# A change to a kernel

A Trainium2 kernel in raw Bass. Each change is traced through the code before it is run; then its result is given, and at the end why.

## The inputs

From the reference program:

~~~python
D_MODEL = 1024
BATCH = 1
SEQ = 512
DEPTH = 2
MEM_LEN = 256
EPS = 1e-6
POS_OFFSET_MAX = 1024
N_GROUPS_MIX = 4
GROUP_W = 256
D_MIX = N_GROUPS_MIX * GROUP_W
MLA_HEADS = 4
MLA_Q_RANK = 256
MLA_KV_RANK = 128
MLA_NOPE = 64
MLA_ROPE = 32
MLA_QK_DIM = MLA_NOPE + MLA_ROPE
MLA_V = GROUP_W // MLA_HEADS
ROPE_THETA = 10000.0
Q_BLOCK = 128
POOL_WINDOWS = (2, 4, 8, 16)
POOL_GROUP = GROUP_W // len(POOL_WINDOWS)
SWA_HEADS = 4
SWA_KV_HEADS = 2
SWA_HEAD_DIM = GROUP_W // SWA_HEADS
SWA_WINDOW = 128
CONV_W = 3
CONV_CH = GROUP_W
A_COLS = MLA_Q_RANK + MLA_KV_RANK + MLA_ROPE
B_COLS = GROUP_W
C_COLS = (SWA_HEADS + 2 * SWA_KV_HEADS) * SWA_HEAD_DIM
D_COLS = 3 * CONV_CH
IN_COLS = A_COLS + B_COLS + C_COLS + D_COLS
XA_HEADS = 4
XA_HEAD_DIM = 64
N_EXPERT_GROUPS = 4
EXPERTS_PER_GROUP = 8
N_EXPERTS = N_EXPERT_GROUPS * EXPERTS_PER_GROUP
TOP_K = 2
D_EXPERT = 256
MOE_BLOCK = 256
kernel_name = "hybrid_parallel_heads_mla_pool_swa_conv_hmoe"
~~~

The reference program's inputs, by name, type and shape:

~~~text
x: float32 [1, 512, 1024]
mem: float32 [1, 256, 1024]
positions: int32 [1, 512]
norm_mix: float32 [2, 1024]
w_in: float32 [2, 1024, 1952]
mla_g_cq: float32 [2, 256]
mla_w_uq: float32 [2, 256, 384]
mla_g_ckv: float32 [2, 128]
mla_w_ukv: float32 [2, 128, 512]
mla_g_q: float32 [2, 96]
mla_g_k: float32 [2, 96]
pool_w: float32 [2, 4, 64, 64]
pool_scale: float32 [2, 256]
swa_g_q: float32 [2, 64]
swa_g_k: float32 [2, 64]
swa_sinks: float32 [2, 4]
conv_w: float32 [2, 3, 256]
conv_b: float32 [2, 256]
mix_out_norm: float32 [2, 1024]
w_mix_out: float32 [2, 1024, 1024]
norm_xa: float32 [2, 1024]
norm_mem: float32 [2, 1024]
xa_w_q: float32 [2, 1024, 256]
xa_w_kv: float32 [2, 1024, 512]
xa_g_q: float32 [2, 64]
xa_g_k: float32 [2, 64]
xa_w_o: float32 [2, 256, 1024]
norm_ffn: float32 [2, 1024]
w_group: float32 [2, 1024, 4]
b_group: float32 [2, 4]
w_expert: float32 [2, 1024, 32]
b_expert: float32 [2, 32]
w_gate: float32 [2, 32, 1024, 256]
w_up: float32 [2, 32, 1024, 256]
w_down: float32 [2, 32, 256, 1024]
~~~

## The kernel

This version passes the check below. Parts that the changes do not touch are left out, as marked.

~~~python
from contextlib import ExitStack
import concourse.bass as bass
from concourse import mybir
import math
import numpy as np
ALU = mybir.AluOpType
ACT = mybir.ActivationFunctionType
F32 = mybir.dt.float32
F32R = mybir.dt.float32r
BF16 = mybir.dt.bfloat16
I32 = mybir.dt.int32
AX_X = mybir.AxisListType.X
P = 128
SEQ = 512
D = 1024
DEPTH = 2
KD = D // P
NT = SEQ // P
MEM = 256
NM = MEM // P
EPS = 1e-6
GW = 256
HD = 64
QK = 96
# ... lines 25 to 33 left out
NG = 4
NE = 32
EPG = NE // NG
FF = 256
SLOTS = 64
# ... lines 39 to 55 left out
        self.full = [0] * 8
# ... lines 57 to 59 left out
    def use(self, name, bank, frees=1):
# ... lines 61 to 159 left out
def moe_plan():
# ... lines 161 to 175 left out
            b.use(("down", p, h), 6 + h, frees=2)
    for n in range(8):
# ... lines 178 to 185 stand in the diff
    max_ready=24, p_ready=24, pn_ready=24, x_updated=2 * NT, qx_copied=NT,
    qx_reduced=NT, qx_ready=NT, qxT_ready=NT, oTx_ready=2, xhi_ready=NT, xlo_ready=1,
    M_ready=1, exp_arg=1, exp_done=1, route_ready=1, layer_done=1,
# ... lines 189 to 193 left out
def build(nc, a, out):
# ... lines 195 to 199 left out
    with ctx:
        base = 16512
        def at(name, shape, dt, offset):
            return nc.alloc_sbuf_tensor_at(name, shape, dt, offset=base + offset)
# ... lines 204 to 209 stand in the diff
        qkA = at("qkA", [P, NT, 8, QK], F32, o + 16384)
        sqO = at("sqO", [P, 2, SEQ], F32, o + 16384)
# ... lines 212 to 216 left out
        w_uq = at("w_uq", [P, 2, 4 * QK], F32, o + 14336)
        w_ukv = at("w_ukv", [P, 512], F32, o + 17408)
# ... lines 219 to 224 left out
        X = at("X", [P, NT, D], F32, o)
# ... lines 226 to 233 left out
        ring1 = at("ring1", [P, KD, 544], F32, o)
        xlo = at("xlo", [P, NT, D], F32R, o)
# ... lines 236 to 243 stand in the diff
        qTx = at("qTx", [P, 2, SEQ], F32, o + 6144)
        oTx = at("oTx", [P, 2, SEQ], F32, o + 10240)
        yhi = at("yhi", [P, 2, D], F32R, o)
# ... lines 247 to 249 left out
        xn = at("xn", [P, 2, D], F32, o)
        cqT = at("cqT", [P, 3, SEQ], F32, o)
        sqC = at("sqC", [P, 2, 384], F32, o + 8192)
# ... lines 253 to 292 left out
        vX = small("vX", [P, NM, GW])
        gains = small("gains", [P, 4, KD])
# ... lines 295 to 304 left out
        b_rt = small("b_rt", [P, 36])
        stat = small("stat", [P, 32])
        rsq_h = small("rsq_h", [P, 32])
        rsq_t = small("rsq_t", [P, 32])
        ssq_x = small("ssq_x", [P, NT])
        rstd_x = small("rstd_x", [P, NT])
# ... lines 311 to 316 left out
        mem_s = small("mem_s", [P, 2, NM])
# ... lines 318 to 331 left out
        ps = ctx.enter_context(nc.psum_tensor("ps", [P, 8, 512], F32))
        S = {n: ctx.enter_context(nc.semaphore(n)) for n in (*LAYER_COUNTS, *MOE_COUNTS)}
        bank_full = [ctx.enter_context(nc.semaphore(f"bank_full{i}")) for i in range(8)]
        bank_free = [ctx.enter_context(nc.semaphore(f"bank_free{i}")) for i in range(8)]
        moe_full = [ctx.enter_context(nc.semaphore(f"moe_full{i}")) for i in range(8)]
        moe_free = [ctx.enter_context(nc.semaphore(f"moe_free{i}")) for i in range(8)]
        ring_in = [ctx.enter_context(nc.semaphore(f"ring_in{i}")) for i in range(2)]
# ... lines 339 to 345 stand in the diff
        OVF_PE, OVF_ACT, OVF_DVE = 7, 2, 8
        def done(l, name, n):
            return l * LAYER_COUNTS[name] + n
        def mdone(lb, name, n):
            return lb * MOE_COUNTS[name] + n
        def full(eng, l, name):
            bank, n, _ = dense.job[name]
            eng.wait_ge(bank_full[bank], l * dense.full[bank] + n)
            return ps[:, bank, :]
# ... lines 355 to 362 left out
        def freed(name):
            return bank_free[dense.job[name][0]]
        def mfreed(name):
            return moe_free[moe.job[name][0]]
        def wait_apart(eng, semaphore, value):
            eng.wait_ge(semaphore, value)
            eng.sem_inc(waited, 1)
        x_d = a["x"].rearrange("b (t p) d -> p (b t) d", p=P)
        out_d = out.rearrange("b (t p) d -> p (b t) d", p=P)
        mem_d = a["mem"].rearrange("b (t p) d -> p (b t) d", p=P)
        pos_d = a["positions"].rearrange("b (t p) -> p (b t)", p=P)
        def lay(name, l):
            return a[name][bass.ds(l, 1)]
# ... lines 376 to 378 left out
        wu_d = a["w_up"].rearrange("l e (p c) n -> (l e) p (c n)", c=KD)
        wd_d = a["w_down"].rearrange("l e (p c) n -> (l e) p (c n)", c=2)
        def expert(w, e):
# ... lines 382 to 388 stand in the diff
            eng.wait_ge(ring_in[1], (l * RING1_DMAS + n) * 16)
# ... lines 390 to 396 stand in the diff
                wait_apart(sp, bank_full[bank], l * dense.full[bank] + n)
            def load_mix(ring, q, l, n):
                w = lay("w_mix_out", l)[:, :, n * 512:(n + 1) * 512]
                def rows(r0, k):
                    return w[:, r0:r0 + k * P, :].rearrange("l (c p) n -> p (l c) n", p=P)
                sp.dma_start(ring[:, 0:2, 0:512], rows(GW, 2)).then_inc(ring_in[q], 16)
                sp.dma_start(ring[:, 2:4, 0:512], rows(3 * GW, 2)).then_inc(ring_in[q], 16)
# ... lines 404 to 408 left out
            def load_pair(l, pair_of_layer, ps_):
                for j in range(2):
                    s = 2 * ps_ + j
                    e = l * NE + pair_of_layer * 2 + j
                    flat = wgu[s][:].rearrange("p u c n -> p u (c n)")
                    sp.dma_start(flat[:, 0, :], expert(wg_d, e)).then_inc(slot_in[s], 16)
# ... lines 415 to 431 stand in the diff
                read(l, ("A", 2))
# ... lines 433 to 446 left out
                for p in range(2, PPB):
                    sp.wait_ge(slots_read[p % 2], l * 8 + 1 + p // 2)
                    load_pair(l, p, p % 2)
                with sp.Fori(1, BATCHES) as b:
# ... lines 451 to 457 stand in the diff
                    wait_apart(sp, slots_read[0], l * 8 + 8 + 1)
                    with sp.Fori(0, n_ovf) as q:
                        e = sp.value_load(ovf[0:1, bass.ds(q + 2, 1)], min_val=0, max_val=NE - 1)
# ... lines 461 to 468 left out
            sp.wait_ge(S["layer_done"], DEPTH + 1)
            sp.dma_start(out_d, X[:]).then_inc(x_out, 16)
            sp.wait_ge(x_out, 16)
        @block.gpsimd
        def _(pool):
            pool.dma_start(pos_i[:], pos_d, allow_slow_non_contiguous=True).then_inc(pos_in, 16)
# ... lines 475 to 503 left out
            pool.nop().then_inc(init_pool, 1)
            n_dma = 0
            def load(dst, src):
                nonlocal n_dma
                n_dma += 1
# ... lines 509 to 523 stand in the diff
                    load(g_qk[0:NOPE, i:i + 1], g[:, 0:NOPE].rearrange("l p -> p l"))
                for i, name in enumerate(("swa_g_q", "swa_g_k", "xa_g_q", "xa_g_k")):
# ... lines 526 to 538 left out
                for half in range(2):
                    load(g_out[half * HALF:(half + 1) * HALF, 6:8],
                         g[:, 2 * GW + half * P:2 * GW + (half + 1) * P].rearrange("l (c p) -> p (l c)", p=HALF))
                load(w_rt[:, :, 0:NG], cols("w_group", l, 0, NG))
# ... lines 543 to 548 stand in the diff
            def copy(dst, src, scale=1.0):
                return nc.scalar.activation(dst, src, ACT.Copy, scale=scale)
            def square(dst, src, **kw):
# ... lines 552 to 567 stand in the diff
                        kind, pair, t, nk = list_[n]
                        u = first + n
# ... lines 570 to 573 left out
                        for h in range(2):
                            bank = full(act, l, ("S", list_[n], h))
                            nc.scalar.activation(Pr[:, n % 4, h, 0:L], bank[:, 0:L], ACT.Exp,
                                                 bias=neg_max[:, n % 4, h:h + 1],
                                                 accum_out=den[:, n % 4, h:h + 1]
                                                 ).then_inc(freed(("S", list_[n], h)), 1)
# ... lines 580 to 582 left out
                        act.nop().then_inc(S["p_ready"], 1)
                    if 2 <= n <= len(list_) + 1:
                        nk = list_[n - 2][3]
                        bank = full(act, l, ("T", list_[n - 2], 0))
                        copy(PT[:, n % 2, 0, 0:nk * P], bank[:, 0:nk * P]
                             ).then_inc(freed(("T", list_[n - 2], 0)), 1)
                    if 3 <= n <= len(list_) + 2 and list_[n - 3][2] == NT - 1:
                        kind, pair = list_[n - 3][:2]
                        bank = full(act, l, ("O", kind, pair))
                        if kind == "xa":
                            copy(oTx[:, pair], bank).then_inc(freed(("O", kind, pair)), 1)
                            act.drain()
                            act.nop().then_inc(S["oTx_ready"], 1)
                        else:
                            if kind == "mla":
                                full(act, l, ("stY", stat_of(("swa", pair))))
                            square(sqO[:, pair], bank).then_inc(freed(("O", kind, pair)), 1)
                            act.drain()
# ... lines 601 to 629 stand in the diff
                        act.wait_ge(S["uC_reduced"], done(l, "uC_reduced", t - 1))
                    bank = full(act, l, ("uC", t, 0))
                    copy(kr[:, t], bank[:, 0:ROPE])
                    square(sqC[:, t % 2, 0:ROPE], bank[:, 0:ROPE], accum_out=ssq_kr[:, t:t + 1])
                    act.drain()
                    copy(qkC[:, t, 0:GW].rearrange("p (g k d) -> p k g d", g=2, k=2),
                         bank[:, ROPE:ROPE + GW].rearrange("p (k g d) -> p k g d", g=2, k=2)
                         ).then_inc(freed(("uC", t, 0)), 1)
                    bank = full(act, l, ("uC", t, 1))
                    copy(vC[:, t], bank[:, P:2 * P])
                    copy(qkC[:, t, GW:], bank[:, 0:P]).then_inc(freed(("uC", t, 1)), 1)
# ... lines 641 to 643 left out
                    act.nop().then_inc(S["uC_copied"], 1)
                for i in range(NM):
                    bank = full(act, l, ("kxT", i))
                    copy(kTx[:, :, i * P:(i + 1) * P], bank[:, 0:2 * P].rearrange("p (c m) -> p c m", c=2),
                         scale=g_qk[:, 5:6]).then_inc(freed(("kxT", i)), 1)
                    act.drain()
                    act.nop().then_inc(S["xa_kv_ready"], 1)
                act.wait_ge(S["uC_reduced"], done(l, "uC_reduced", NT))
                for m in range(3):
                    bank = full(act, l, ("A", m))
                    square(sqA[:, m], bank).then_inc(freed(("A", m)), 1)
                    act.drain()
                    act.nop().then_inc(S["sqA_ready"], 1)
                full(act, l, ("stA",))
                for m in range(2):
# ... lines 659 to 662 left out
                    copy(U0[:, 16:528], bank).then_inc(freed(("B", m)), 1)
                    act.drain()
                    act.nop().then_inc(S["u_ready"], 1)
                act.wait_ge(S["sA_ready"], done(l, "sA_ready", 1))
                for t in range(NT):
# ... lines 668 to 670 left out
                    copy(qkA[:, t, 0:4], bank[:, 0:384].rearrange("p (h d) -> p h d", h=4), scale=sA[:, t, 0:1]).then_inc(freed(("qA", t)), 1)
# ... lines 672 to 674 left out
                    copy(vA[:, t].rearrange("p (h d) -> p h d", h=4), kv[:, :, 1, :],
                         scale=sA[:, t, 1:2]).then_inc(freed(("kvA", t)), 1)
# ... lines 677 to 680 left out
                    act.nop().then_inc(S["qkA_copied"], 1)
                for t in range(NT):
                    bank = full(act, l, ("cT", t))
                    copy(qTC[:, :, t * P:(t + 1) * P], bank[:, 0:2 * P].rearrange("p (c m) -> p c m", c=2),
                         scale=g_qk[:, 2:3]).then_inc(freed(("cT", t)), 1)
                    act.drain()
                    act.nop().then_inc(S["cT_ready"], 1)
                def gate_copy(i, name):
# ... lines 689 to 691 left out
                    copy(U0[:, 0:SEQ], bank).then_inc(freed(name), 1)
                    act.drain()
                    act.nop().then_inc(S["c_ready"], 1)
                def pool_square(m):
# ... lines 696 to 698 left out
                    square(sqY[:, 0:SEQ], bank, scale=pool_s[:, m:m + 1]).then_inc(freed(("pool", m)), 1)
                    act.drain()
                    act.nop().then_inc(S["sqY_ready"], 1)
                def conv_square(m):
# ... lines 703 to 706 left out
                    act.nop().then_inc(S["sqY_ready"], 1)
                def query_transposed(t):
                    bank = full(act, l, ("qAT", t))
                    copy(qTA[0:QK, :, t * P:(t + 1) * P], bank[0:QK].rearrange("p (h m) -> p h m", h=4),
                         scale=g_qk[0:QK, 0:1]).then_inc(freed(("qAT", t)), 1)
                    act.drain()
                    act.nop().then_inc(S["qkAT_ready"], 1)
# ... lines 714 to 722 left out
                query_transposed(3)
                conv_square(0)
# ... lines 725 to 740 stand in the diff
                    bank = full(act, l, ("qxT", t))
                    copy(qTx[:, :, t * P:(t + 1) * P], bank[:, 0:2 * P].rearrange("p (c m) -> p c m", c=2),
                         scale=g_qk[:, 4:5]).then_inc(freed(("qxT", t)), 1)
                    act.drain()
# ... lines 745 to 754 stand in the diff
                nc.scalar.activation(rt[:, 11, 0:NT], rt[:, 11, 0:NT], ACT.Exp)
                act.drain()
                act.nop().then_inc(S["exp_done"], 1)
                with act.Fori(0, BATCHES) as b:
                    lb = l * BATCHES + b
                    for c in range(0, KD, 2):
                        bank = mfull(act, lb, ("gather", c))
                        copy(xgT[:, c], bank, scale=gains[:, 2, c:c + 1]).then_inc(mfreed(("gather", c)), 1)
                        act.drain()
                        act.nop().then_inc(S["xg_ready"], 1)
                    for p in range(PPB):
                        bank = mfull(act, lb, ("GT", p))
                        copy(Wt[:, p % 2], bank).then_inc(mfreed(("GT", p)), 1)
                        act.drain()
                        act.nop().then_inc(S["Wt_ready"], 1)
# ... lines 770 to 774 left out
                        act.nop().then_inc(S["silu_ready"], 1)
# ... lines 776 to 779 left out
                        act.nop().then_inc(S["hhT_ready"], 1)
                        for h in range(2):
                            bank = mfull(act, lb, ("down", p, h))
                            if p == 0 and h == 0:
                                act.wait_ge(S["ws_ready"], mdone(lb, "ws_ready", 1))
                            copy(yhi[:, p % 2, h * 512:(h + 1) * 512], bank, scale=ws[:, p:p + 1]
# ... lines 786 to 792 stand in the diff
                    with act.Fori(0, n_ovf) as q:
# ... lines 794 to 798 left out
                        copy(yhi[0:SLOTS, 0].rearrange("p (h n) -> p h n", h=2), ps[0:SLOTS, 6:8, :],
                             scale=wsq[0:SLOTS]).then_inc(ovf_act, 1)
        @block.vector
        def _(dve):
            tt, ts, stt = nc.vector.tensor_tensor, nc.vector.tensor_scalar, nc.vector.scalar_tensor_tensor
            def signal(name):
                dve.drain()
                dve.nop().then_inc(S[name], 1)
            def mean_eps(dst, src, n):
                ts(dst, src, 1.0 / n, EPS, ALU.mult, ALU.add)
            def rsqrt(dst, v, n):
                h, w = rsq_h[:, 0:n], rsq_t[:, 0:n]
                dve.drain()
                ts(h, v, -0.5, None, ALU.mult)
                ts(dst.bitcast(I32), v.bitcast(I32), 1, None, ALU.logical_shift_right)
                dve.drain()
                ts(dst.bitcast(I32), dst.bitcast(I32), -1.0, RSQRT_MAGIC, ALU.mult, ALU.add)
                for _ in range(3):
                    dve.drain()
                    tt(w, dst, dst, ALU.mult)
                    dve.drain()
                    tt(w, w, h, ALU.mult)
                    dve.drain()
                    stt(dst, w, 1.5, dst, ALU.add, ALU.mult)
                dve.drain()
# ... lines 824 to 826 left out
            def transposed(l, s, t, gain):
                for h in range(2):
                    bank = full(dve, l, ("xT", s, t, h))
                    g = gains[:, gain, 4 * h:4 * h + 4].unsqueeze(2).to_broadcast([P, 4, P])
# ... lines 831 to 840 stand in the diff
                    if n < len(list_):
# ... lines 842 to 868 left out
                    if 2 <= n <= len(list_) + 1:
                        nk = list_[n - 2][3]
                        bank = full(dve, l, ("T", list_[n - 2], 1))
                        nc.vector.tensor_copy(PT[:, n % 2, 1, 0:nk * P], bank[:, 0:nk * P]
                                              ).then_inc(freed(("T", list_[n - 2], 1)), 1)
                    if 3 <= n <= len(list_) + 2 and list_[n - 3][2] == NT - 1 and list_[n - 3][0] != "xa":
# ... lines 875 to 877 left out
                        ts(yT[:, c], bank, g_out[:, c:c + 1], None, ALU.mult).then_inc(freed(("O", kind2, pair2)), 1)
# ... lines 879 to 881 left out
            def evacuate_stat(l, c):
                bank = full(dve, l, ("stY", c))
                nc.vector.tensor_copy(ssqY[:, c], bank[:, 0:NT]).then_inc(freed(("stY", c)), 1)
            def argmax_first(vals, n, m, oh, tmp):
# ... lines 886 to 893 left out
                tt(oh, io, rt[:, 15, 0:NT].unsqueeze(2).to_broadcast([P, NT, n]), ALU.is_equal)
                dve.drain()
# ... lines 896 to 902 stand in the diff
            posf = rope0[:, 3, 0, 0:NT]
# ... lines 904 to 927 left out
            dve.nop().then_inc(rope_arg, 1)
# ... lines 929 to 932 left out
            ts(past[:, 0:7], iota[:, 1:8], float(SLOTS), None, ALU.mult)
            nc.vector.memset(ovf_f[:], 0.0)
            dve.drain()
# ... lines 936 to 950 stand in the diff
                        g = gains[:, 3, 4 * h:4 * h + 4].unsqueeze(2).to_broadcast([P, 4, P])
# ... lines 952 to 957 stand in the diff
                    g1 = g_rope[:, i, 0:16].unsqueeze(1).to_broadcast([P, NT, 16])
                    g2 = g_rope[:, i, 16:32].unsqueeze(1).to_broadcast([P, NT, 16])
                    tt(table[:, :, 0, 0:16], cossin[:, 0], g1, ALU.mult)
# ... lines 961 to 968 stand in the diff
                                            sqC[:, i, 0:GW].rearrange("p (h d) -> p h d", h=4), AX_X, ALU.add)
# ... lines 970 to 975 stand in the diff
                    tt(knx[:, i].rearrange("p (h d) -> p h d", h=4), bank[:, 0:GW].rearrange("p (h d) -> p h d", h=4),
                       r, ALU.mult).then_inc(freed(("kvx", i)), 1)
                    signal("kx_ready")
# ... lines 979 to 1010 left out
                for m in range(3):
                    bank = emptied(dve, l, ("A", m))
                    ts(cqT[:, m], bank, g_cq[:, m:m + 1], None, ALU.mult).then_inc(freed(("A", m)), 1)
# ... lines 1014 to 1018 left out
                ts(st[:, :, 1], v[:, :, 1], 1.0 / KVR, EPS, ALU.mult, ALU.add).then_inc(freed(("stA",)), 1)
                rsqrt(flat(sA), stat[:, 0:8], 8)
                signal("sA_ready")
                for m in range(2):
# ... lines 1023 to 1040 left out
                    dve.nop().then_inc(S["u_free"], 1)
                    dve.nop().then_inc(S["pooled_ready"], 1)
# ... lines 1043 to 1049 left out
                for t in range(NT):
                    bank = emptied(dve, l, ("cT", t))
                    ts(kTC[:, t * P:(t + 1) * P], bank[:, 2 * P:3 * P], g_qk[:, 3:4], None,
                       ALU.mult).then_inc(freed(("cT", t)), 1)
# ... lines 1054 to 1070 left out
                def conv_in(i, name):
# ... lines 1072 to 1074 left out
                    tt(U1[:, 2:514], bank, U0[:, 0:SEQ], ALU.mult).then_inc(freed(name), 1)
# ... lines 1076 to 1083 left out
                def conv_gate(i, name):
                    bank = full(dve, l, name)
                    tt(U2[:, 0:SEQ], bank, U2[:, 0:SEQ], ALU.mult).then_inc(freed(name), 1)
# ... lines 1087 to 1089 left out
                def pool_out(m):
                    bank = emptied(dve, l, ("pool", m))
                    ts(yT[:, m], bank, pool_s[:, 2 + m:3 + m], None, ALU.mult).then_inc(freed(("pool", m)), 1)
                    signal("yT_ready")
                def key_transposed(t):
                    bank = full(dve, l, ("kAT", t))
                    ts(kTA[0:QK, :, t * P:(t + 1) * P], bank[0:QK].rearrange("p (h m) -> p h m", h=4),
                       g_qk[0:QK, 1:2], None, ALU.mult).then_inc(freed(("kAT", t)), 1)
# ... lines 1098 to 1119 left out
                for t in range(NT):
                    for g in range(NG):
                        for h in range(2):
                            bank = full(dve, l, ("mix", t, g, h))
                            xh = X[:, t, h * 512:(h + 1) * 512]
                            stt(xh, bank, rstdY[:, g, t:t + 1], xh, ALU.mult, ALU.add
                                ).then_inc(freed(("mix", t, g, h)), 1)
# ... lines 1127 to 1136 stand in the diff
                                            sqx[:, t % 2].rearrange("p (h d) -> p h d", h=4), AX_X, ALU.add)
                    signal("qx_reduced")
# ... lines 1139 to 1147 left out
                for t in range(NT):
                    for h in range(2):
                        bank = full(dve, l, ("wo", t, h))
                        xh = X[:, t, h * 512:(h + 1) * 512]
# ... lines 1152 to 1161 stand in the diff
                signal("xlo_ready")
                def r32(i):
                    return rt[:, i].rearrange("p (t e) -> p t e", t=NT)
                def r4(i):
                    return rt[:, i, 0:16].rearrange("p (t e) -> p t e", t=NT)
                def r1(i):
# ... lines 1168 to 1176 stand in the diff
                argmax_first(r4(0), NG, r1(2), r4(3), r4(4))
                tt(r4(4), r4(0), r1(2).to_broadcast([P, NT, NG]), ALU.subtract)
# ... lines 1179 to 1263 left out
                dve.nop().then_inc(freed(("rank",)), 1)
# ... lines 1265 to 1305 left out
                with dve.If(n_ovf > 0):
                    with dve.Fori(0, n_ovf) as q:
                        tile = before + q
                        def step():
                            dve.drain()
                            dve.nop().then_inc(ovf_dve, 1)
# ... lines 1312 to 1353 left out
        def _(pe):
# ... lines 1355 to 1369 left out
            def flip(out_, in_):
# ... lines 1371 to 1381 stand in the diff
                for c in range(KD):
# ... lines 1383 to 1445 left out
            def sum_channels(l, c, n, sq):
                pe.wait_ge(S["sqY_ready"], done(l, "sqY_ready", n))
                bank = bank_of(l, ("stY", c))
                for t in range(NT):
                    last = mm(bank[:, t:t + 1], sq[:, t * P:(t + 1) * P], ones[:, 0:1], start=True, stop=True)
                last.then_inc(filled(("stY", c)), 1)
# ... lines 1452 to 1458 stand in the diff
                            last = flip(bank[:, c * P:(c + 1) * P], memx[:, i, 4 * h + c::KD])
                        last.then_inc(filled(("memT", i, h)), 1)
                ring0_wait(pe, l, 1)
                for i in range(NM):
                    pe.wait_ge(S["hmT_ready"], done(l, "hmT_ready", 2 * i + 2))
# ... lines 1464 to 1467 left out
                for t in range(NT):
                    pe.wait_ge(S["hT_ready"], done(l, "hT_ready", 2 * t + 2))
                    tokens(l, ("uC", t, 0), hT, t, ring1, 0, ROPE + GW)
                    tokens(l, ("uC", t, 1), hT, t, ring1, ROPE + GW, 544)
                for i in range(NM):
                    pe.wait_ge(S["kx_ready"], done(l, "kx_ready", i + 1))
# ... lines 1474 to 1492 left out
                pe.wait_ge(params_in, (l + 1) * PARAM_DMAS * 16)
                for t in range(NT):
# ... lines 1495 to 1500 left out
                    mm(bank, cqT[:, 2, q], w_ukv[:], start=True, stop=True).then_inc(filled(("kvA", t)), 1)
# ... lines 1502 to 1559 left out
                for t in range(NT):
                    pe.wait_ge(S["hT_ready"], done(l, "hT_ready", 2 * NT + 2 * t + 2))
# ... lines 1562 to 1568 left out
                pe.wait_ge(S["xa_kv_ready"], done(l, "xa_kv_ready", 2 * NM))
# ... lines 1570 to 1572 left out
                for t in range(NT):
                    for h in range(2):
# ... lines 1575 to 1579 left out
                        last.then_inc(filled(("wo", t, h)), 1)
# ... lines 1581 to 1584 left out
                for t in range(NT):
                    pe.wait_ge(S["hT_ready"], done(l, "hT_ready", 4 * NT + 2 * t + 2))
# ... lines 1587 to 1596 left out
                for j in range(NT):
                    last = mm(bank[:, NT * NE:(NT + 1) * NE], ones16[:], M16[:, j, :], start=j == 0, stop=j == NT - 1)
# ... lines 1599 to 1605 stand in the diff
                    for c in range(KD):
                        bank = mbank_of(lb, ("gather", c))
# ... lines 1608 to 1612 left out
                    pe.nop().then_inc(S["gathered"], 1)
# ... lines 1614 to 1619 left out
                    pe.wait_ge(S["xg_ready"], mdone(lb, "xg_ready", KD))
# ... lines 1621 to 1627 left out
                    for p in range(PPB):
# ... lines 1629 to 1661 left out
                        pe.nop().then_inc(slots_read[p % 2], 1)
# ... lines 1663 to 1728 left out
~~~

## The check

Each version is built for the chip and then run in the instruction-level simulator with its race detector on. The run must end, and the outputs must be finite and agree with the reference within bounds. A version can fail by a data race, a semaphore race, a deadlock, NaN or inf, wrong values, a read of memory that it has not written, or a refusal by the build. The simulator fills memory that was never written with NaN and refuses most reads of bytes that still belong to an earlier tile.

## Change 1, to the kernel above

~~~diff
--- before.py
+++ after.py
@@ -178,8 +178,8 @@
         b.use(("comb", PPB - 1, n), n % 4)
     return b
 LAYER_COUNTS = dict(
-    mem_ssq=1, mem_rstd=1, memx_ready=NM, hmT_ready=2 * NM, kx_squared=NM, kx_ready=NM,
-    xa_kv_ready=2 * NM, x_ssq=1 + 2 * NT, x_rstd=1 + 2 * NT, xn_ready=3 * NT, hT_ready=6 * NT,
+    mem_ssq=1, mem_rstd=1, hmT_ready=2 * NM, kx_squared=NM, kx_ready=NM,
+    xa_kv_ready=2 * NM, x_ssq=3, x_rstd=3, xn_ready=NT, hT_ready=6 * NT,
     uC_copied=NT, uC_reduced=NT, qC_ready=NT, cT_ready=2 * NT, sqA_ready=3, cqT_ready=3,
     sA_ready=1, u_ready=2, u_free=2, pooled_ready=2, qkA_copied=NT, qkA_reduced=NT,
     qkA_ready=NT, qkAT_ready=2 * NT, c_ready=2, z_done=2, yD_ready=2, sqY_ready=8, yT_ready=8,
@@ -204,6 +204,8 @@
         E_BYTES = 3 * 8192
         wgu = [at(f"wgu{s}", [P, 2, KD, FF], F32, s * E_BYTES) for s in range(4)]
         wdn = [at(f"wdn{s}", [P, 2, D], F32, s * E_BYTES + 16384) for s in range(4)]
+        memx = at("memx", [P, NM, D], F32, 0)
+        hmT = at("hmT", [P, KD, MEM], F32, 8192)
         o = 2 * E_BYTES
         qTA = at("qTA", [P, 4, SEQ], F32, o)
         kTA = at("kTA", [P, 4, SEQ], F32, o + 8192)
@@ -236,8 +238,6 @@
         M16 = at("M16", [P, NT, NE], BF16, o + 16384)
         o += 17408
         yT = at("yT", [P, 8, SEQ], F32, o)
-        memx = at("memx", [P, NM, D], F32, o)
-        hmT = at("hmT", [P, KD, MEM], F32, o + 8192)
         qkC = at("qkC", [P, NT, 384], F32, o + 8192)
         qx = at("qx", [P, NT, GW], F32, o)
         sqx = at("sqx", [P, 2, GW], F32, o + 4096)
@@ -339,7 +339,8 @@
         slot_in = [ctx.enter_context(nc.semaphore(f"slot_in{i}")) for i in range(4)]
         slots_read = [ctx.enter_context(nc.semaphore(f"slots_read{i}")) for i in range(2)]
         sem = lambda n: ctx.enter_context(nc.semaphore(n))
-        x_in, mem_in, pos_in, params_in, x_out = map(sem, ("x_in", "mem_in", "pos_in", "params_in", "x_out"))
+        x_in, mem_in, pos_in, gains_in, params_in, x_out = map(
+            sem, ("x_in", "mem_in", "pos_in", "gains_in", "params_in", "x_out"))
         consts, init_pool, init_dve, sin_ready = map(sem, ("consts", "init_pool", "init_dve", "sin_ready"))
         rope_arg, waited = map(sem, ("rope_arg", "waited"))
         ovf_w, ovf_pe, ovf_act, ovf_dve = map(sem, ("ovf_w", "ovf_pe", "ovf_act", "ovf_dve"))
@@ -382,7 +383,7 @@
             return w[bass.ds(e, 1)].rearrange("e p n -> p (e n)")
         RING0_DMAS = 9
         RING1_DMAS = 12
-        PARAM_DMAS = 37
+        PARAM_DMAS = 35
         def ring0_wait(eng, l, n):
             eng.wait_ge(ring_in[0], (l * RING0_DMAS + n) * 16)
         def ring1_wait(eng, l, n):
@@ -390,7 +391,6 @@
         block = ctx.enter_context(nc.Block())
         @block.sync
         def _(sp):
-            sp.dma_start(memx[:], mem_d).then_inc(mem_in, 16)
             sp.dma_start(X[:], x_d).then_inc(x_in, 16)
             def read(l, name):
                 bank, n, _ = dense.job[name]
@@ -415,17 +415,16 @@
                     sp.dma_start(flat[:, 1, :], expert(wu_d, e)).then_inc(slot_in[s], 16)
                     sp.dma_start(wdn[s][:].rearrange("p c n -> p (c n)"), expert(wd_d, e)).then_inc(slot_in[s], 16)
             with sp.Fori(0, DEPTH) as l:
+                sp.wait_ge(slots_read[0], l * 8 + 1)
+                sp.dma_start(memx[:], mem_d).then_inc(mem_in, 16)
                 sp.wait_ge(S["gathered"], l * BATCHES + 1)
                 sp.dma_start(ring0[:], cols("xa_w_kv", l, 0, 512)).then_inc(ring_in[0], 16)
                 sp.dma_start(ring1[:, :, 0:ROPE], cols("w_in", l, C_B - ROPE, C_B)).then_inc(ring_in[1], 16)
                 sp.dma_start(ring1[:, :, ROPE:544], cols("w_in", l, C_C, C_D)).then_inc(ring_in[1], 16)
-                with sp.If(l > 0):
-                    sp.wait_ge(S["layer_done"], l + 1)
-                    sp.dma_start(memx[:], mem_d).then_inc(mem_in, 16)
-                sp.wait_ge(slots_read[0], l * 8 + 1)
-                load_pair(l, 0, 0)
                 read(l, ("kvx", NM - 1))
                 sp.dma_start(ring0[:, :, 0:384], cols("w_in", l, 0, 384)).then_inc(ring_in[0], 16)
+                sp.wait_ge(S["mem_rstd"], done(l, "mem_rstd", 1))
+                load_pair(l, 0, 0)
                 read(l, ("uC", NT - 1, 1))
                 sp.dma_start(ring1[:, :, 0:256], cols("w_in", l, C_B, C_C)).then_inc(ring_in[1], 16)
                 sp.dma_start(ring1[:, :, 256:512], cols("w_in", l, C_D + 256, C_D + 512)).then_inc(ring_in[1], 16)
@@ -451,7 +450,7 @@
                     for p in range(PPB):
                         sp.wait_ge(slots_read[p % 2], l * 8 + b * 2 + 1 + p // 2)
                         load_pair(l, b * PPB + p, p % 2)
-                wait_apart(sp, S["route_ready"], l + 1)
+                wait_apart(sp, S["route_ready"], l + 2)
                 n_ovf = sp.value_load(ovf[0:1, 0:1], min_val=0, max_val=OVF - 1)
                 before = sp.value_load(ovf[0:1, 1:2], min_val=0, max_val=DEPTH * OVF)
                 with sp.If(n_ovf > 0):
@@ -509,15 +508,17 @@
                 pool.dma_start(dst, src, allow_slow_non_contiguous=True).then_inc(params_in, 16)
             def across(src, n):
                 return src.partition_broadcast(n)
+            def load_gain(i, name, semaphore):
+                pool.dma_start(gains[:, i, :], lay(name, l).rearrange("l (p c) -> p (l c)", c=KD),
+                               allow_slow_non_contiguous=True).then_inc(semaphore, 16)
             with pool.Fori(0, DEPTH) as l:
-                n_dma = 0
-                pool.wait_ge(S["layer_done"], l + 1)
-                for i, name in enumerate(("norm_mix", "norm_xa", "norm_ffn", "norm_mem")):
-                    load(gains[:, i, :], lay(name, l).rearrange("l (p c) -> p (l c)", c=KD))
+                n_dma = 2
+                pool.wait_ge(S["route_ready"], l + 1)
+                load_gain(3, "norm_mem", gains_in)
+                load_gain(0, "norm_mix", gains_in)
+                load_gain(1, "norm_xa", params_in)
                 load(g_cq[:, 0:2], lay("mla_g_cq", l).rearrange("l (c p) -> p (l c)", p=P))
                 load(g_cq[:, 2:3], lay("mla_g_ckv", l).rearrange("l (c p) -> p (l c)", p=P))
-                load(w_uq[:], lay("mla_w_uq", l).rearrange("l (c p) n -> p (l c) n", p=P))
-                load(w_ukv[:], lay("mla_w_ukv", l).rearrange("l p n -> p (l n)"))
                 for i, name in enumerate(("mla_g_q", "mla_g_k")):
                     g = lay(name, l)
                     load(g_rope[:, i, :], g[0, NOPE:QK].partition_broadcast(P))
@@ -543,6 +544,10 @@
                 load(w_rt[:, :, NG:NG + NE], cols("w_expert", l, 0, NE))
                 load(b_rt[:, 0:NG], lay("b_group", l)[0].partition_broadcast(P))
                 load(b_rt[:, NG:NG + NE], lay("b_expert", l)[0].partition_broadcast(P))
+                pool.wait_ge(S["layer_done"], l + 1)
+                load_gain(2, "norm_ffn", params_in)
+                load(w_uq[:], lay("mla_w_uq", l).rearrange("l (c p) n -> p (l c) n", p=P))
+                load(w_ukv[:], lay("mla_w_ukv", l).rearrange("l p n -> p (l n)"))
             assert n_dma == PARAM_DMAS, n_dma
         @block.scalar
         def _(act):
@@ -552,16 +557,17 @@
                 return nc.scalar.activation(dst, src, ACT.Square, **kw)
             act.wait_ge(rope_arg, 1)
             nc.scalar.activation(cossin[:], rope0[:, 4:6], ACT.Sin).then_inc(sin_ready, 1)
-            def normalise(l, s, t):
-                act.wait_ge(S["x_rstd"], done(l, "x_rstd", 1 if s == 0 else 2 + NT * (s - 1) + t))
+            def normalise(l, t):
+                act.wait_ge(S["x_rstd"], done(l, "x_rstd", 1))
                 if t >= 2:
-                    full(act, l, ("xT", s, t - 2, 1))
+                    full(act, l, ("xT", 0, t - 2, 1))
                 copy(xn[:, t % 2], X[:, t], scale=rstd_x[:, t:t + 1]).then_inc(S["xn_ready"], 1)
             def sum_squares(l, s, t):
                 act.wait_ge(S["x_updated"], done(l, "x_updated", NT * (s - 1) + t + 1))
                 square(xn[:, t % 2], X[:, t], accum_out=ssq_x[:, t:t + 1])
                 act.drain()
-                act.nop().then_inc(S["x_ssq"], 1)
+                if t == NT - 1:
+                    act.nop().then_inc(S["x_ssq"], 1)
             def attend(l, list_, first):
                 for n in range(len(list_) + 4):
                     if n < len(list_):
@@ -601,29 +607,27 @@
                             act.nop().then_inc(S["sqY_ready"], 1)
             with act.Fori(0, DEPTH) as l:
                 act.wait_ge(S["layer_done"], l + 1)
+                act.wait_ge(x_in, 16)
+                for t in range(NT):
+                    square(xn[:, t % 2], X[:, t], accum_out=ssq_x[:, t:t + 1])
+                    act.drain()
+                act.nop().then_inc(S["x_ssq"], 1)
                 act.wait_ge(mem_in, (l + 1) * 16)
                 for i in range(NM):
                     square(xn[:, i], memx[:, i], accum_out=mem_s[:, 0, i:i + 1])
-                act.drain()
+                    act.drain()
                 act.nop().then_inc(S["mem_ssq"], 1)
-                act.wait_ge(x_in, 16)
-                for t in range(NT):
-                    square(xn[:, t % 2], X[:, t], accum_out=ssq_x[:, t:t + 1])
-                    act.drain()
-                act.nop().then_inc(S["x_ssq"], 1)
+                normalise(l, 0)
+                normalise(l, 1)
                 act.wait_ge(S["mem_rstd"], done(l, "mem_rstd", 1))
                 for i in range(NM):
-                    copy(memx[:, i], memx[:, i], scale=mem_s[:, 1, i:i + 1]).then_inc(S["memx_ready"], 1)
-                normalise(l, 0, 0)
-                normalise(l, 0, 1)
-                for i in range(NM):
                     bank = full(act, l, ("kvx", i))
-                    copy(vX[:, i], bank[:, GW:]).then_inc(S["xa_kv_ready"], 1)
-                    square(sqC[:, i, 0:GW], bank[:, 0:GW]).then_inc(freed(("kvx", i)), 1)
+                    copy(vX[:, i], bank[:, GW:], scale=mem_s[:, 1, i:i + 1]).then_inc(S["xa_kv_ready"], 1)
+                    square(sqC[:, i, 0:GW], bank[:, 0:GW], scale=mem_s[:, 1, i:i + 1]).then_inc(freed(("kvx", i)), 1)
                     act.drain()
                     act.nop().then_inc(S["kx_squared"], 1)
-                normalise(l, 0, 2)
-                normalise(l, 0, 3)
+                normalise(l, 2)
+                normalise(l, 3)
                 act.wait_ge(S["kx_ready"], done(l, "kx_ready", NM))
                 for t in range(NT):
                     if t >= 2:
@@ -725,16 +729,14 @@
                 conv_square(1)
                 attend(l, units, 0)
                 for t in range(NT):
-                    if t >= 2:
-                        full(act, l, ("xT", 1, t - 2, 1))
                     sum_squares(l, 1, t)
-                    normalise(l, 1, t)
+                act.wait_ge(S["x_rstd"], done(l, "x_rstd", 2))
                 for t in range(NT):
                     bank = full(act, l, ("qx", t))
                     if t >= 2:
                         act.wait_ge(S["qx_reduced"], done(l, "qx_reduced", t - 1))
-                    copy(qx[:, t], bank[:, 0:GW])
-                    square(sqx[:, t % 2], bank[:, 0:GW]).then_inc(freed(("qx", t)), 1)
+                    copy(qx[:, t], bank[:, 0:GW], scale=rstd_x[:, t:t + 1])
+                    square(sqx[:, t % 2], bank[:, 0:GW], scale=rstd_x[:, t:t + 1]).then_inc(freed(("qx", t)), 1)
                     act.drain()
                     act.nop().then_inc(S["qx_copied"], 1)
                 for t in range(NT):
@@ -745,10 +747,10 @@
                     act.nop().then_inc(S["qxT_ready"], 1)
                 attend(l, cross, len(units))
                 for t in range(NT):
-                    if t >= 2:
-                        full(act, l, ("xT", 2, t - 2, 1))
                     sum_squares(l, 2, t)
-                    normalise(l, 2, t)
+                act.wait_ge(S["x_rstd"], done(l, "x_rstd", 3))
+                full(act, l, ("wo", NT - 1, 1))
+                for t in range(NT):
                     copy(xhi[:, t], X[:, t], scale=rstd_x[:, t:t + 1]).then_inc(S["xhi_ready"], 1)
                 act.wait_ge(S["exp_arg"], done(l, "exp_arg", 1))
                 nc.scalar.activation(rt[:, 4, 0:NT * NG], rt[:, 4, 0:NT * NG], ACT.Exp)
@@ -786,7 +788,7 @@
                                  ).then_inc(mfreed(("down", p, h)), 1)
                             act.drain()
                             act.nop().then_inc(S["yhi_ready"], 1)
-                wait_apart(act, S["route_ready"], l + 1)
+                wait_apart(act, S["route_ready"], l + 2)
                 n_ovf = act.value_load(ovf[0:1, 0:1], min_val=0, max_val=OVF - 1)
                 before = act.value_load(ovf[0:1, 1:2], min_val=0, max_val=DEPTH * OVF)
                 with act.If(n_ovf > 0):
@@ -831,10 +833,10 @@
                     tt(hT[:, 4 * h:4 * h + 4, t * P:(t + 1) * P], bank.rearrange("p (c m) -> p c m", c=4), g,
                        ALU.mult).then_inc(freed(("xT", s, t, h)), 1)
                     signal("hT_ready")
-            def tile_rstd(l, s, t):
-                dve.wait_ge(S["x_ssq"], done(l, "x_ssq", 2 + NT * (s - 1) + t))
-                mean_eps(stat[:, 0:1], ssq_x[:, t:t + 1], D)
-                rsqrt(rstd_x[:, t:t + 1], stat[:, 0:1], 1)
+            def stream_rstd(l, s):
+                dve.wait_ge(S["x_ssq"], done(l, "x_ssq", s + 1))
+                mean_eps(stat[:, 0:NT], ssq_x[:], D)
+                rsqrt(rstd_x[:], stat[:, 0:NT], NT)
                 signal("x_rstd")
             def attend(l, list_, first):
                 for n in range(len(list_) + 4):
@@ -896,7 +898,7 @@
             for bank in range(8):
                 dve.sem_inc(bank_free[bank], 1)
                 dve.sem_inc(moe_free[bank], 1)
-            for s_ in (*slots_read, S["layer_done"], S["gathered"]):
+            for s_ in (*slots_read, S["layer_done"], S["gathered"], S["route_ready"]):
                 dve.sem_inc(s_, 1)
             dve.wait_ge(init_pool, 1)
             dve.wait_ge(pos_in, 16)
@@ -936,15 +938,7 @@
             dve.nop().then_inc(init_dve, 1)
             dve.wait_ge(sin_ready, 1)
             with dve.Fori(0, DEPTH) as l:
-                dve.wait_ge(S["mem_ssq"], done(l, "mem_ssq", 1))
-                mean_eps(stat[:, 0:NM], mem_s[:, 0], D)
-                rsqrt(mem_s[:, 1], stat[:, 0:NM], NM)
-                signal("mem_rstd")
-                dve.wait_ge(S["x_ssq"], done(l, "x_ssq", 1))
-                mean_eps(stat[:, 0:NT], ssq_x[:], D)
-                rsqrt(rstd_x[:], stat[:, 0:NT], NT)
-                signal("x_rstd")
-                dve.wait_ge(params_in, (l + 1) * PARAM_DMAS * 16)
+                dve.wait_ge(gains_in, (l + 1) * 2 * 16)
                 for i in range(NM):
                     for h in range(2):
                         bank = full(dve, l, ("memT", i, h))
@@ -952,6 +946,14 @@
                         tt(hmT[:, 4 * h:4 * h + 4, i * P:(i + 1) * P], bank.rearrange("p (c m) -> p c m", c=4), g,
                            ALU.mult).then_inc(freed(("memT", i, h)), 1)
                         signal("hmT_ready")
+                stream_rstd(l, 0)
+                dve.wait_ge(S["mem_ssq"], done(l, "mem_ssq", 1))
+                mean_eps(stat[:, 0:NM], mem_s[:, 0], D)
+                rsqrt(mem_s[:, 1], stat[:, 0:NM], NM)
+                signal("mem_rstd")
+                for t in range(NT):
+                    transposed(l, 0, t, 0)
+                dve.wait_ge(params_in, (l + 1) * PARAM_DMAS * 16)
                 tt(pool_s[:, 2:4], pool_s[:, 0:2], g_out[:, 0:2], ALU.mult)
                 nc.vector.memset(g_qk[HD:QK, 0:2], 1.0)
                 for table, i in ((rope_q, 0), (rope_k, 1)):
@@ -961,8 +963,6 @@
                     tt(table[:, :, 0, 16:32], cossin[:, 0], g2, ALU.mult)
                     stt(table[:, :, 1, 0:16], cossin[:, 1], -1.0, g2, ALU.mult, ALU.mult)
                     tt(table[:, :, 1, 16:32], cossin[:, 1], g1, ALU.mult)
-                for t in range(NT):
-                    transposed(l, 0, t, 0)
                 dve.wait_ge(S["kx_squared"], done(l, "kx_squared", NM))
                 for i in range(NM):
                     nc.vector.tensor_reduce(stat[:, 8 + 4 * i:12 + 4 * i].unsqueeze(2),
@@ -970,6 +970,10 @@
                 dve.drain()
                 mean_eps(stat[:, 0:8], stat[:, 8:16], HD)
                 rsqrt(stat[:, 16:24], stat[:, 0:8], 8)
+                for i in range(NM):
+                    ts(stat[:, 16 + 4 * i:20 + 4 * i], stat[:, 16 + 4 * i:20 + 4 * i], mem_s[:, 1, i:i + 1], None,
+                       ALU.mult)
+                dve.drain()
                 for i in range(NM):
                     bank = full(dve, l, ("kvx", i))
                     r = stat[:, 16 + 4 * i:20 + 4 * i].unsqueeze(2).to_broadcast([P, 4, HD])
@@ -1127,10 +1131,9 @@
                         dve.drain()
                     dve.nop().then_inc(S["x_updated"], 1)
                     if t > 0:
-                        tile_rstd(l, 1, t - 1)
                         transposed(l, 1, t - 1, 1)
-                tile_rstd(l, 1, NT - 1)
                 transposed(l, 1, NT - 1, 1)
+                stream_rstd(l, 1)
                 for t in range(NT):
                     dve.wait_ge(S["qx_copied"], done(l, "qx_copied", t + 1))
                     nc.vector.tensor_reduce(rC[:, t, 0:4].unsqueeze(2),
@@ -1152,10 +1155,9 @@
                         tt(xh, bank, xh, ALU.add).then_inc(freed(("wo", t, h)), 1)
                     signal("x_updated")
                     if t > 0:
-                        tile_rstd(l, 2, t - 1)
                         transposed(l, 2, t - 1, 2)
-                tile_rstd(l, 2, NT - 1)
                 transposed(l, 2, NT - 1, 2)
+                stream_rstd(l, 2)
                 dve.wait_ge(S["xhi_ready"], done(l, "xhi_ready", NT))
                 for t in range(NT):
                     stt(xlo[:, t], X[:, t], rstd_x[:, t:t + 1], xhi[:, t].bitcast(F32), ALU.mult, ALU.subtract)
@@ -1168,9 +1170,12 @@
                     return rt[:, i, 0:NT].unsqueeze(2)
                 bank = full(dve, l, ("route",))
                 lg = bank[:, 0:36 * NT].rearrange("p (t e) -> p t e", t=NT)
-                tt(r4(0), lg[:, :, 0:NG], b_rt[:, 0:NG].unsqueeze(1).to_broadcast([P, NT, NG]), ALU.add)
-                tt(r32(1), lg[:, :, NG:36], b_rt[:, NG:36].unsqueeze(1).to_broadcast([P, NT, NE]), ALU.add
+                tt(r4(0), lg[:, :, 0:NG], rstd_x[:].unsqueeze(2).to_broadcast([P, NT, NG]), ALU.mult)
+                tt(r32(1), lg[:, :, NG:36], rstd_x[:].unsqueeze(2).to_broadcast([P, NT, NE]), ALU.mult
                    ).then_inc(freed(("route",)), 1)
+                dve.drain()
+                tt(r4(0), r4(0), b_rt[:, 0:NG].unsqueeze(1).to_broadcast([P, NT, NG]), ALU.add)
+                tt(r32(1), r32(1), b_rt[:, NG:36].unsqueeze(1).to_broadcast([P, NT, NE]), ALU.add)
                 dve.drain()
                 nc.vector.tensor_reduce(r1(2), r4(0), AX_X, ALU.max)
                 dve.drain()
@@ -1371,11 +1376,16 @@
                 k = in_.shape[0]
                 return nc.tensor.transpose(out_, in_, ident[0:k, 0:k])
             def transpose_tile(l, s, t):
-                pe.wait_ge(S["xn_ready"], done(l, "xn_ready", NT * s + t + 1))
+                if s == 0:
+                    pe.wait_ge(S["xn_ready"], done(l, "xn_ready", t + 1))
+                    tile = xn[:, t % 2]
+                else:
+                    pe.wait_ge(S["x_updated"], done(l, "x_updated", NT * (s - 1) + t + 1))
+                    tile = X[:, t]
                 for h in range(2):
                     bank = bank_of(l, ("xT", s, t, h))
                     for c in range(4):
-                        last = flip(bank[:, c * P:(c + 1) * P], xn[:, t % 2, 4 * h + c::KD])
+                        last = flip(bank[:, c * P:(c + 1) * P], tile[:, 4 * h + c::KD])
                     last.then_inc(filled(("xT", s, t, h)), 1)
             def tokens(l, name, lhs, t, w, c0, c1, n=0):
                 bank = bank_of(l, name)
@@ -1452,7 +1462,7 @@
             pe.wait_ge(init_pool, 1)
             with pe.Fori(0, DEPTH) as l:
                 for i in range(NM):
-                    pe.wait_ge(S["memx_ready"], done(l, "memx_ready", i + 1))
+                    pe.wait_ge(mem_in, (l + 1) * 16)
                     for h in range(2):
                         bank = bank_of(l, ("memT", i, h))
                         for c in range(4):
@@ -1599,7 +1609,7 @@
                 last.then_inc(filled(("rank",)), 1)
                 wait_apart(pe, S["xhi_ready"], done(l, "xhi_ready", NT))
                 wait_apart(pe, S["xlo_ready"], done(l, "xlo_ready", 1))
-                wait_apart(pe, S["route_ready"], l + 1)
+                wait_apart(pe, S["route_ready"], l + 2)
                 with pe.Fori(0, BATCHES) as b:
                     lb = l * BATCHES + b
                     pe.wait_ge(S["G_ready"], mdone(lb, "G_ready", 1))
~~~

### Trace

1. Inventory, in diff order.
- Counts: `memx_ready` goes, `x_ssq=3`, `x_rstd=3`, `xn_ready=NT`.
- Layout: `memx` goes to bytes 0..8191 and `hmT` to 8192..16383, both inside `wgu[0]`.
- Semaphores: `gains_in` is new and `PARAM_DMAS` is 35.
- sync: the first `memx` DMA goes, the per-layer one waits only on `slots_read[0]`, and `load_pair(l, 0, 0)` moves after `kvx` and `mem_rstd`. Route waits become `l + 2`.
- gpsimd: most loads are gated by `route_ready`; `gains[:, 2]`, `w_uq` and `w_ukv` by `layer_done`.
- scalar: X squares come first, `memx` is no longer scaled, rstd moves into `vX`, `sqC`, `qx`, `sqx`; `xhi` comes after `x_rstd` 3.
- vector: `stream_rstd`, an extra `route_ready` increment at init, `r` times mem rstd, logits times `rstd_x`.
- tensor: transposes read `memx` and `X` directly; the `memx_ready` wait becomes `mem_in`.

2. Parameter count. The old 37 included four gains, leaving 33 others. The new `n_dma = 2` plus 33 gives 35, and `load_gain` sends gains 1 and 2 to `params_in`, so 35 increments arrive. `gains_in` gets two per layer, and vector waits for `(l + 1) * 2 * 16`. Gains 3 and 0 are the ones read before the `params_in` wait. The count closes.

3. `route_ready` values. Init makes it 1; routing of layer 0 makes it 2. gpsimd waits for 1 at l=0 and 2 at l=1. sync, scalar and tensor wait for `l + 2`, that is 2 and then 3. All printed users agree.

4. Are early parameter loads overwriting live bytes? `w_rt` is read by the route matmul and `b_rt` by vector before `route_ready`. `gains[:, 2, ...]` is read in the MoE gather, and its load stands after `pool.wait_ge(S["layer_done"], l + 1)`, as do the aliased `w_uq` and `w_ukv`. Some loads (526 to 538) are left out; the printed ones close.

5. Start-of-layer cycle check. Scalar: X squares, `x_ssq`, `mem_in`, `mem_ssq`, then `x_rstd`. Vector: memT evacuation (needs tensor, which needs `mem_in`), `stream_rstd(l, 0)`, `mem_rstd`, then `transposed`. Scalar needs `mem_rstd` before `kvx` squares, and vector gives it before `xT` t=2 is required. No cycle is seen. sync's `mem_rstd` wait also closes.

6. Slot 0 reuse inside a layer. `load_pair(l, 0, 0)` overwrites `memx` and `hmT`. `read(l, ("kvx", NM - 1))` shows tensor finished with `hmT` (and so with `memx`), and `mem_rstd` shows scalar's squares are over. Closed.

7. Arithmetic. Tokens are rows, so rstd commutes with the matmul. `vX` is scaled by `mem_s[:, 1, i]`. The square computes (scale·in)², and `r` is the normalised-key rsqrt times mem rstd, multiplied onto the raw bank, after a drain. `qx` and `sqx` take `rstd_x`. Logits are multiplied, drained, then biased. Values hold. Each new instruction reads one PSUM tensor at most.

8. `rstd_x` and `ssq_x`. `sum_squares` increments only at t=3, giving 1, 2, 3 per layer, matching `s + 1`. Vector writes `wo` sums to X only after `x_ssq` 2, so the squares have ended; the s=1 transposes ended with `transposed`. Closed. X reads by tensor wait on `x_updated`, raised after a drain in the s=2 loop by `signal`.

9. What went with `memx_ready`? The old tensor wait chained: `memx_ready` came from scalar, after `act.wait_ge(S["layer_done"], l + 1)`. So at l=1 tensor could write no memT bank until vector and scalar had finished layer 0. Now it waits only for `mem_in` 32.

10. When does `mem_in` reach 32? sync at l=1 waits `slots_read[0]` for 9. That is met when the last even pair has been read; the last odd pair signals `slots_read[1]`. sync passes `route_ready` early. So `memx` can land before the last combination is over.

11. Are memT banks free then? The last MoE jobs are `("comb", PPB - 1, n)` on banks `n % 4`, so n=4..7 fill banks 0..3 last, and vector adds them into X. Their release is `moe_free`; a dense user's release is `bank_free`, another semaphore. If `bank_of` waits only on `bank_free`, already met from layer 0's dense part, tensor may transpose `memx` into a bank vector still reads. `bank_of`, memT's bank numbers and tensor's layer end are left out, so this is open: a race if memT uses a bank in 0..3. The Trainium skill's PSUM page has two engines on one bank and quadrant as a collision, unarbitrated.

12. Same removal on sync. The old `sp.wait_ge(S["layer_done"], l + 1)` stood before `memx` and `load_pair(l, 0, 0)`. The overflow path does `wait_apart(sp, slots_read[0], l * 8 + 8 + 1)` before loading an expert, so it reuses slot pair 0. Does the next `memx` DMA wait for tensor's last overflow read? `slots_read[0]` at 9 was satisfied before overflow began. Only something in 461 to 468 could hold it, and those are left out. If `n_ovf > 0` in layer 0, and the slot is 0, `memx` lands in `wgu[0]` while tensor may read it. Whether routing overflows depends on data.

13. Does something else order overflow before the DMA? The new `gathered` wait stands after the `memx` DMA, and concerns a batch's gather only. Scalar's `layer_done` wait protects `load_pair` through `mem_rstd`, but not `memx`.

14. Correction to step 8's scope: `xhi` now waits for `x_rstd` 3 and the last `wo`, stricter than before. `xn` is written by squares at s=1 and s=2 with no tensor reader left, so the dropped `xT` waits are not needed.

15. Weighing. Counts, math and in-layer reuse hold. The weak place is the boundary from layer 0 to layer 1: two `layer_done` protections vanished, one over PSUM between MoE combination and memT, one over slot 0 between overflow and `memx`. Neither has a printed line to replace it, though the deciding lines are partly unseen. The forecast is a data race at that boundary, held with moderate confidence.

Verdict before the run: it fails with a data race (chance of passing: 42 in 100).

### Result

The version failed with a data race.

~~~text
PsumBankConflict: PSUM bank conflict (core 0): PE WRITE(ps) and the earlier DVE READ(ps) both use PSUM bank 0, partitions 0-31, and nothing orders them: the earlier instruction is DVE instruction #825 and engine PE is only synchronized with DVE instructions through #824.
Prior Instruction I-3908 : DVE TensorTensor wait:S[moe_full0]>=R[DVE_tmp_3905] out=[dt.float32@X_73_set+2048:[[4096, 128], [1, 512]]] in=[dt.float32@ps_set:[[4096, 128], [1, 512]], dt.float32@X_73_set+2048:[[4096, 128], [1, 512]]] op=AluOpType.add  update:S[moe_free0]++1
Current Instruction I-4060 :  PE Matmult wait:S[bank_free0]>=R[PE_tmp_4057] out=[dt.float32@ps_set:[[4096, 128], [1, 128]]] in=[dt.float32@ident_114_set:[[128, 128], [1, 128]], dt.float32@memx_57_set:[[2048, 128], [8, 128]]] start_tensor_calc=True stop_tensor_calc=True is_transpose=True tile_size=(128, 128) tile_position=(0, 0) 
~~~

## Trying a fix

Step 11 found it: at l=1 PE's memx transpose (I-4060) waits bank_free0, while DVE's combination add (I-3908, DVE #825) releases moe_free0; PE is ordered only through #824. PE needs `layer_done`; step 12's likely overflow hazard needs it on sync only when `n_ovf > 0`.

~~~diff
--- before.py
+++ after.py
@@ -466,4 +466,6 @@
                         sp.dma_start(wdn[0][:].rearrange("p c n -> p (c n)"), expert(wd_d, row)).then_inc(ovf_w, 16)
                     wait_apart(sp, ovf_pe, (before + n_ovf) * OVF_PE)
+                with sp.If(n_ovf > 0):
+                    wait_apart(sp, S["layer_done"], l + 2)
             sp.wait_ge(S["layer_done"], DEPTH + 1)
             sp.dma_start(out_d, X[:]).then_inc(x_out, 16)
@@ -1462,4 +1464,5 @@
             pe.wait_ge(init_pool, 1)
             with pe.Fori(0, DEPTH) as l:
+                pe.wait_ge(S["layer_done"], l + 1)
                 for i in range(NM):
                     pe.wait_ge(mem_in, (l + 1) * 16)
~~~

The PE wait orders every memT transpose after layer 0's combination reads, provided `layer_done` is raised after them, as scalar's use implies. Its initial increment makes l=0 pass. The sync wait follows the overflow loads, so it should close no cycle, and `memx` still loads early without overflow. The risks are the second `If` beside left-out lines and a fault in another early load that this one hid, such as a left-out parameter load. Chance of passing: 77 in 100.

The patched version passed the check.

The pass confirms that `pe.wait_ge(S["layer_done"], l + 1)` clears the reported conflict; it was not run on a chip. That hunk cures the fault and gives up transposing `memx` before layer 0 ends. The need for the sync hunk is a guess: the context of its own diff prints `wait_apart(sp, ovf_pe, (before + n_ovf) * OVF_PE)`, which already holds sync until tensor's overflow counts are complete, and only the lines that raise `ovf_pe` are left out. It is not proven; where `n_ovf > 0` the hunk gives up the early `memx` load.

## Why change 1 failed

The rule in force comes from the message: two engines that use one PSUM bank and the same partitions must be ordered. The passing kernel held tensor back at a layer start by `memx_ready`, which scalar raised only after `act.wait_ge(S["layer_done"], l + 1)`.

The PE hunk waits for 2 at l=1, as init gives 1. The line that raises `layer_done` is not printed. A chip would be exposed too: the Trainium skill's PSUM page says that hardware does not arbitrate a TensorE write against a VectorE read of one bank and quadrant, and that colliding reads mostly get wrong data.

The trace in hindsight. Right, and by the right cause: steps 9 to 11 decided it. One detail is false: step 13 calls the `gathered` wait new, but `sp.wait_ge(S["gathered"], l * BATCHES + 1)` is an unchanged line of the diff, and the `slots_read[0]` wait and the `memx` DMA were moved ahead of it; the step's conclusion does not depend on this. Step 11 rested on left-out lines (`bank_of`, the memT banks); the message settles both. The second suspicion, in steps 12 and 13, that `memx` may land in slot 0 during overflow reads, is largely answered by a line that only the fix's diff prints: with `n_ovf > 0`, `wait_apart(sp, ovf_pe, (before + n_ovf) * OVF_PE)` stands between the overflow loads and the next layer's `memx` DMA. It closes the pair if tensor's last `ovf_pe` increment follows its last read of slot 0; tensor's overflow lines are left out, and no message names that pair. The patched version adds a wait against it, so its pass does not show whether the hazard was there.

To carry over. When a change drops a wait on an intermediate signal such as `memx_ready`, list what that signal's producer had itself waited for. Where two semaphore sets guard the same PSUM banks, find the line that orders the last user of one set before the first user of the other across the loop's turn.
